# A change to a kernel

A Trainium2 kernel in raw Bass. Each change is traced through the code before it is run; then its result is given, and at the end why.

## The inputs

From the reference program:

~~~python
D_MODEL = 1024
BATCH = 1
SEQ = 2048
DEPTH = 1
D_MIX = D_MODEL
D_POOL = D_MIX // 2
POOL_WINDOWS = (2, 4, 8, 16)
N_POOL_GROUPS = len(POOL_WINDOWS)
POOL_GROUP = D_POOL // N_POOL_GROUPS
D_CONV = D_MIX - D_POOL
CONV_WIDTH = 3
D_PROJ = D_POOL + 3 * D_CONV
N_EXPERTS = 16
N_EXPERT_GROUPS = 4
EXPERTS_PER_GROUP = N_EXPERTS // N_EXPERT_GROUPS
TOP_K = 2
D_EXPERT = D_MODEL // 2
EXPERT_BLOCK = 128
ALPHA = float((2 * DEPTH) ** 0.25)
BETA = float((8 * DEPTH) ** -0.25)
LN_EPS = 1e-5
kernel_name = "hybrid_pool_conv_grouped_moe_deepnorm"
_drawn_inputs = setup_inputs
def setup_inputs(seed: int = 0) -> dict:
    key = jax.random.key(seed)
    ks = jax.random.split(key, 20)
    f32 = jnp.float32
    nrm = lambda k, shape: jax.random.normal(k, shape, f32)
    return {
        "x": nrm(ks[0], (BATCH, SEQ, D_MODEL)),
        "ln_in_g": 1.0 + 0.02 * nrm(ks[1], (D_MODEL,)),
        "ln_in_b": 0.02 * nrm(ks[2], (D_MODEL,)),
        "w_in": nrm(ks[3], (DEPTH, D_MODEL, D_PROJ)) * D_MODEL ** -0.5,
        "pool_w": nrm(ks[4], (DEPTH, N_POOL_GROUPS, POOL_GROUP, POOL_GROUP)) * POOL_GROUP ** -0.5,
        "pool_scale": 1.0 + 0.1 * nrm(ks[5], (DEPTH, D_POOL)),
        "conv_w": nrm(ks[6], (DEPTH, CONV_WIDTH, D_CONV)) * CONV_WIDTH ** -0.5,
        "conv_b": 0.02 * nrm(ks[7], (DEPTH, D_CONV)),
        "w_out": nrm(ks[8], (DEPTH, D_MIX, D_MODEL)) * (D_MIX ** -0.5 * BETA),
        "ln1_g": 1.0 + 0.02 * nrm(ks[9], (DEPTH, D_MODEL)),
        "ln1_b": 0.02 * nrm(ks[10], (DEPTH, D_MODEL)),
        "w_router": nrm(ks[11], (D_MODEL, N_EXPERTS)) * D_MODEL ** -0.5,
        "router_bias": 0.01 * nrm(ks[12], (N_EXPERTS,)),
        "exp_w1": nrm(ks[13], (DEPTH, N_EXPERTS, D_MODEL, D_EXPERT)) * D_MODEL ** -0.5,
        "exp_w3": nrm(ks[14], (DEPTH, N_EXPERTS, D_MODEL, D_EXPERT)) * D_MODEL ** -0.5,
        "exp_w2": nrm(ks[15], (DEPTH, N_EXPERTS, D_EXPERT, D_MODEL)) * (D_EXPERT ** -0.5 * BETA),
        "ln2_g": 1.0 + 0.02 * nrm(ks[16], (DEPTH, D_MODEL)),
        "ln2_b": 0.02 * nrm(ks[17], (DEPTH, D_MODEL)),
    }
def setup_inputs(seed=0):
    import zlib
    import numpy as np
    out = dict(_drawn_inputs(seed))
    spreads = {}
    factors = {}
    for name, (base, spread) in spreads.items():
        noise = np.random.default_rng([zlib.crc32(name.encode()), seed]).standard_normal(out[name].shape)
        drawn = base * np.exp(spread * noise) if base else spread * noise
        out[name] = __import__('jax').numpy.asarray(drawn.astype(out[name].dtype))
    for name, factor in factors.items():
        out[name] = (out[name] * factor).astype(out[name].dtype)
    return out
~~~

## The kernel

This version passes the check below. Parts that the changes do not touch are left out, as marked.

~~~python
from contextlib import ExitStack
import numpy as np
import concourse.bass as bass
import concourse.mybir as mybir
F32 = mybir.dt.float32
F32R = mybir.dt.float32r
F16 = mybir.dt.float16
I32 = mybir.dt.int32
U32 = mybir.dt.uint32
ACT = mybir.ActivationFunctionType
ALU = mybir.AluOpType
AX = mybir.AxisListType
P = 128
SEQ = 2048
D = 1024
KT = D // P
CHUNK = 512
NCH = SEQ // CHUNK
TPC = CHUNK // P
NT = SEQ // P
# ... lines 21 to 24 left out
NE = 16
NEG = 4
EPG = NE // NEG
# ... lines 28 to 36 left out
MU = NCH * CU
# ... lines 38 to 58 left out
def build(nc, x, ln_in_g, ln_in_b, w_in, pool_w, pool_scale, conv_w, conv_b, w_out, ln1_g, ln1_b,
          w_router, router_bias, exp_w1, exp_w3, exp_w2, ln2_g, ln2_b, out):
    h0_dram = nc.dram_tensor("h0_scratch", (SEQ, D), F32).ap()
    h1_dram = nc.dram_tensor("h1_scratch", (SEQ, ROW), F32).ap()
    sum_dram = nc.dram_tensor("sum_scratch", (SEQ, D), F32).ap()
    x_rows, out_rows = x[0], out[0]
    w_in_v = w_in[0].rearrange("(k p) (s g c) -> p k s g c", p=P, s=4, g=NG)
    w_out_v = w_out[0].rearrange("(a b r p) (n c) -> p b n a r c", p=P, a=2, b=2, n=2)
    w1_v = exp_w1[0].rearrange("(g i) (k p) f -> i g p k f", p=P, g=NEG)
    w3_v = exp_w3[0].rearrange("(g i) (k p) f -> i g p k f", p=P, g=NEG)
    w2_v = exp_w2[0].rearrange("(g i) (k p) n -> i g p k n", p=P, g=NEG)
    with ExitStack() as ctx:
        def sb(name, shape, dt=F32):
            return ctx.enter_context(nc.sbuf_tensor(name, shape, dt))
        def sem(name):
            return ctx.enter_context(nc.semaphore(name))
        def aligned(name, to):
            gap = (to - (nc.sbuf_base + 31) // 32 * 32) % PHASE
            if gap:
                sb(name, [P, gap // 4])
        ring_hi = sb("ring_hi", [P, RING, UNIT], F32R)
        ring_hi_end = nc.sbuf_base
        ring_at = ring_hi_end - 4 * RING * UNIT
        ring_lo = sb("ring_lo", [P, RING, UNIT], F32R)
# ... lines 83 to 92 stand in the diff
        lists = sb("lists", [P, 2, COLS], F16)
        seen = sb("seen", [P, NE], F16)
# ... lines 95 to 101 stand in the diff
        arena = sb("arena", [P, ARENA])
        arena_at = nc.sbuf_base - 4 * ARENA
        LOW = ARENA - (EU - 2) * UNIT
        class Place:
            def __init__(self, at=arena_at, end=arena_at + 4 * LOW):
                self.at, self.end = at, end
            def __call__(self, name, shape, dt=F32):
                size = (2 if dt == F16 else 4) * int(np.prod(shape[1:]))
                step = ALIGN if size >= 512 else 32
                self.at = (self.at + step - 1) // step * step
                t = nc.alloc_sbuf_tensor_at(name, shape, dt, offset=self.at)
                self.at += size
                assert self.at <= self.end, (name, self.at - self.end)
                return t
        m = Place(end=arena_at + 4 * ARENA)
        g_1 = m("g_1", [P, D])
        b_1 = m("b_1", [P, D])
        hres = m("hres", [P, TPC, D])
# ... lines 120 to 129 stand in the diff
        b_in = m("b_in", [P, D])
        hrow = m("hrow", [P, 2, D])
        pw_hi = m("pw_hi", [P, NG, P], F32R)
        pw_lo = m("pw_lo", [P, NG, P], F32R)
        vext = m("vext", [P, HIST + CHUNK])
        sum_a = m("sum_a", [P, HIST + CHUNK])
        sum_a_at = m.at - 4 * (HIST + CHUNK)
        sum_b = m("sum_b", [P, HIST + CHUNK])
        sum_b_at = m.at - 4 * (HIST + CHUNK)
        zext = m("zext", [P, CONV_W - 1 + CHUNK])
        cacc = m("cacc", [P, CHUNK])
        vhist = m("vhist", [P, NG, HIST])
        zhist = m("zhist", [P, NG, CONV_W - 1])
        edge = m("edge", [P, NG, HIST])
        cw = m("cw", [P, CONV_W, NG])
        cb = m("cb", [P, NG])
        ps = m("ps", [P, NG])
        pw_raw = h1t[:, 0:NG, :]
        class Routing:
            def __init__(self, c, work, keep, rows, cols):
                n = lambda name: f"{name}_{c}"
                te = [P, TPC, NE]
                self.shift = work(n("shift"), te)
                self.prob = work(n("prob"), te)
                self.sel = work(n("sel"), te)
                self.wins = work(n("wins"), [P, TPC * NEG, EPG, EPG])
# ... lines 156 to 171 left out
                self.code_i = keep(n("code_i"), [P, 2, TPC], I32)
                self.col_i = keep(n("col_i"), [P, 2, TPC], I32)
                self.row_i = keep(n("row_i"), [P, 2, TPC], I32)
# ... lines 175 to 185 left out
        rt = [Routing(0, within("h1t", 4 * D), within("sum_b", ext), within("sum_a", ext), within("h1t", 4 * D)),
# ... lines 187 to 199 left out
        end = r("end", [P, NE])
        over = r("over", [P, NE, NE])
        tb_a = r("tb_a", [P, NBP + 1, NE])
        f_e = r("f_e", [P, NBP + 1])
        f_next = r("f_next", [P, NBP])
        f_same = r("f_same", [P, NBP])
        f_step = r("f_step", [P, NBP])
        f_col = r("f_col", [P, NBP])
        h1t_b = Place(ring_lo_end - 4 * 2 * UNIT, ring_lo_end)("h1t_b", [P, KT, P])
        raw = within("h1t", 4 * D)
        raw_i = raw("raw_i", [P, COLS])
        raw_i2 = raw("raw_i2", [P, P])
        raw_s = raw("raw_s", [P, NE])
        e = Place()
        xt_hi = e("xt_hi", [P, KT, P], F32R)
        xt_lo = e("xt_lo", [P, KT, P], F32R)
        act_a = e("act_a", [P, DE])
        hid = e("hid", [P, DE])
        ht_hi = e("ht_hi", [P, FT, P], F32R)
        ht_lo = e("ht_lo", [P, FT, P], F32R)
        srow = e("srow", [P, D])
        fstats = e("fstats", [P, 2, 6])
# ... lines 222 to 232 stand in the diff
        e = Place(ring_hi_end - 4 * (RING - EU) * UNIT, ring_hi_end)
        g_2 = e("g_2", [P, D])
        b_2 = e("b_2", [P, D])
        rrow = e("rrow", [P, D])
        nrow = e("nrow", [P, D])
        e = Place(ring_lo_end - 4 * (RING - EU) * UNIT, ring_lo_end)
        arow = e("arow", [P, D])
        orow = e("orow", [P, D])
        acc = [ctx.enter_context(nc.psum_tensor(f"acc{i}", [P, 512], F32)) for i in range(4)]
        aux = ctx.enter_context(nc.psum_tensor("aux", [P, 512], F32))
        tp = [ctx.enter_context(nc.psum_tensor(f"tp{i}", [P, 4, P], F32)) for i in range(2)]
        logits = ctx.enter_context(nc.psum_tensor("logits", [P, 512], F32))
        first_banks = [tp, [a[:].rearrange("p (q t) -> p q t", t=P) for a in acc[2:4]], tp, tp]
        last_banks = [tp, [a[:].rearrange("p (q t) -> p q t", t=P) for a in acc[0:2]]]
        ht_v = [a[:, RING1:RING1 + 2, :].rearrange("p u (k t) -> p (u k) t", t=CHUNK) for a in (ring_hi, ring_lo)]
        mix_v = [a[:, RING1 + 2:RING, :].rearrange("p u (k t) -> p (u k) t", t=CHUNK) for a in (ring_hi, ring_lo)]
        s_gin = sem("ln_in_loaded")
        s_const = sem("const_loaded")
        s_cset = sem("const_set")
        s_pw = sem("pool_w_split")
        s_stage = [sem(f"stage{j}_in") for j in range(EU)]
        s_hi = sem("unit_hi")
# ... lines 255 to 288 left out
        s_log = sem("logits_done")
        s_dve = sem("dve_chain")
# ... lines 291 to 301 left out
        s_lst = sem("lists_done")
        s_taken = sem("lists_taken")
        s_gates = sem("gates_ready")
        s_gout = sem("gates_out")
# ... lines 306 to 308 left out
        s_gat = sem("gathered")
# ... lines 310 to 345 left out
        def _(sp):
            def load_mixer(j):
                if j < 8:
                    s0 = 2 if j % 2 == 0 else 0
                    dst = stage[:, j % 2, :].rearrange("p (k s c) -> p k s c", k=KT, s=2)
                    for i in range(2):
                        sp.dma_start(dst[:, :, i], w_in_v[:, :, s0 + i, j // 2, :]).then_inc(s_stage[j % 2], 16)
                else:
                    n, b = divmod(j - 8, 2)
                    dst = stage[:, j % 2, :].rearrange("p (a r c) -> p a r c", a=2, r=2)
                    for i in range(2):
                        sp.dma_start(dst[:, i], w_out_v[:, b, n, i]).then_inc(s_stage[j % 2], 16)
            def x_first(t):
                sp.dma_start(hres[:, t, :], x_rows[t * P:(t + 1) * P, :]).then_inc(s_x0[t], 16)
            x_first(0)
            sp.dma_start(g_in[:], bc(ln_in_g)).then_inc(s_gin, 16)
            sp.dma_start(b_in[:], bc(ln_in_b)).then_inc(s_gin, 16)
            x_first(1)
            for j in range(CU):
                if j >= 2:
                    sp.wait_ge(s_lo, j - 1)
                load_mixer(j)
                if j < 2:
                    x_first(j + 2)
            for c in range(1, NCH):
                for j in range(CU):
                    sp.wait_ge(s_lo, c * CU + j - 1)
                    load_mixer(j)
            def load_expert(ex, j):
                v = (w1_v, w3_v, w2_v)[j // 2]
                kts = v.shape[3] // 2
                src = v[ex // NEG, ex % NEG, :, (j % 2) * kts:(j % 2 + 1) * kts, :]
                dst = staged(j)[:, 0, :].rearrange("p (k c) -> p k c", k=kts)
                sp.dma_start(dst, src).then_inc(s_stage[j], 16)
            for j in (0, 1, 4, 2, 3, 5):
                if j < 2:
                    sp.wait_ge(s_lo, MU - 1 + j)
                elif j == 4:
# ... lines 384 to 393 stand in the diff
                    load_expert(ex, j)
        @block.tensor
        def _(pe):
            def three(dst, w_hi, w_lo, x_hi, x_lo, start, stop):
                nc.tensor.matmul(dst, w_hi, x_hi, start=start, stop=False)
                nc.tensor.matmul(dst, w_hi, x_lo, start=False, stop=False)
                return nc.tensor.matmul(dst, w_lo, x_hi, start=False, stop=stop)
            def unit_cols(slot, lo, n):
                return [a[:, slot, lo:lo + n] for a in (ring_hi, ring_lo)]
            def section(slot, which, bank, cols=slice(0, CHUNK)):
                for k in range(KT):
                    w = unit_cols(slot, (2 * k + which) * P, P)
                    mm = three(acc[bank][:, cols], *w, ht_v[0][:, k, cols], ht_v[1][:, k, cols], k == 0, k == KT - 1)
                return mm
            def first_units():
                for h in range(2):
                    pe.wait_ge(s_trlo, 4 * h + 4)
                    for j in range(2):
                        pe.wait_ge(s_lo, j + 1)
                        for which in range(2):
                            mm = section(j, which, 2 * j + which, slice(h * 2 * P, (h + 1) * 2 * P))
                            if h == 1:
                                mm.then_inc(s_sec[2 * j + which], 1)
# ... lines 417 to 434 left out
            def pool_map(c, g):
# ... lines 436 to 441 left out
                if c >= 2 and g == 0:
                    pe.wait_ge(s_taken, c - 1)
# ... lines 444 to 450 left out
            def route_tile(c, t):
# ... lines 452 to 456 left out
                mm.then_inc(s_log, 1)
            LAST = NCH - 1
            before = logits[:, NT * NE:NT * NE + TPC * NE]
            counts = logits[:, NT * NE + TPC * NE:NT * NE + (TPC + 1) * NE]
            def ranks(c, last=False):
                rm = rt[c].mask
                if c == 0:
                    pe.wait_ge(s_kset, N_SET)
                pe.wait_ge(s_mask, c + 1)
                nc.tensor.matmul(before.rearrange("p (t e) -> p t e", e=NE), ones[:],
                                 seen[:].unsqueeze(1).to_broadcast([P, TPC, NE]), start=True, stop=False)
                for t in range(1, TPC):
                    nc.tensor.matmul(before[:, t * NE:], ones[:], rm[:, 0:TPC - t, :].rearrange("p t e -> p (t e)"),
                                     start=False, stop=False)
                mm = nc.tensor.matmul(before, upper[:], rm[:].rearrange("p t e -> p (t e)"), start=False, stop=True)
                if last:
                    nc.tensor.matmul(counts, ones[:], seen[:], start=True, stop=False)
                    for t in range(TPC):
                        mm = nc.tensor.matmul(counts, ones[:], rm[:, t, :], start=False, stop=t == TPC - 1)
                mm.then_inc(s_pre, 1)
            def list_tiles(c):
                for k in range(2):
                    pe.wait_ge(s_hot, 2 * c + k + 1)
                    for t in range(TPC):
                        mm = nc.tensor.matmul(aux[:, k * COLS:(k + 1) * COLS], rt[c].hot_r[:, k, t, :],
                                              rt[c].hot_c[:, k, t, :], start=t == 0, stop=t == TPC - 1)
                mm.then_inc(s_lst, 1)
            def chunk(c, first, last):
                if first:
                    first_units()
                for j in range(2 if first else 0, 8):
# ... lines 488 to 492 left out
                    for which in range(2):
                        sct = (j % 2) * 2 + which
                        if g == 0 and not first:
# ... lines 496 to 503 left out
                    if not first:
# ... lines 505 to 509 left out
                    for a in range(2):
                        for q in range(2):
                            k = 4 * a + 2 * b + q
                            w = [mix_v[i][:, k, t * P:(t + 1) * P] for i in range(2)]
                            xs = unit_cols(j % RING1, (2 * a + q) * 512, 512)
                            mm = three(acc[t][:], *w, *xs, b == 0 and a == 0 and q == 0, b == 1 and a == 1 and q == 1)
                    if b == 1:
                        mm.then_inc(s_out, 1)
                    return mm
                for j in range(8, 10 if last else CU):
                    n, b = divmod(j - 8, 2)
                    if j == 8:
                        if not last:
                            tr_tile(c + 1, 0)
                        pe.wait_ge(s_mix, (c * NG + 3) * 2)
                    if j == 9:
                        pe.wait_ge(s_mix, (c * NG + 4) * 2)
                    pe.wait_ge(s_lo, c * CU + j + 1)
                    for t in range(TPC):
                        if j == 8:
                            pe.wait_ge(s_free[t], (c + 1) * NG)
                        if j == 10:
                            pe.wait_ge(s_res, c * 2 * TPC + t + 1)
# ... lines 533 to 538 stand in the diff
                        ranks(c - 1)
                    if last and j == 9:
# ... lines 541 to 548 stand in the diff
                        pe.wait_ge(s_res, c * 2 * TPC + t + 1)
                        half(10, t, 1, 0)
                        half(11, t, 1, 1)
            pe.wait_ge(s_cset, 1)
            for t in range(2):
                tr_tile(0, t)
            chunk(0, True, False)
            for c in range(1, NCH - 1):
                chunk(c, False, False)
            chunk(LAST, False, True)
            def h1_last(t):
                pe.wait_ge(s_h1, LAST * TPC + t + 1)
                if t < 2:
                    pe.wait_ge(s_res, NCH * 2 * TPC)
                else:
                    pe.wait_ge(s_h1tc, (LAST * TPC + t - 1) * 2)
                for b in range(2):
                    for q in range(4):
                        k = 4 * b + q
                        mm = nc.tensor.transpose(last_banks[t % 2][b][:, q, :], hres[:, t, k * P:(k + 1) * P], ident[:])
                    mm.then_inc(s_h1t, 1)
            def route_last(t):
                pe.wait_ge(s_h1tc, (LAST * TPC + t + 1) * 2)
# ... lines 572 to 575 left out
                mm.then_inc(s_log, 1)
# ... lines 577 to 581 left out
            ranks(LAST, True)
            list_tiles(LAST)
            def x_tile(b):
                pe.wait_ge(s_gat, b * 16 + 16)
# ... lines 586 to 630 left out
            nb = pe.value_load(nblocks[0:1, 0:1], min_val=NE, max_val=NB)
# ... lines 632 to 648 left out
        def _(act):
# ... lines 650 to 655 left out
            def unit_ahead(c, j, last):
                ja = j + RING1 - 1
                if ja >= CU and last:
# ... lines 659 to 683 left out
            def route_exp(c):
                act.wait_ge(s_ex, c + 1)
                nc.scalar.activation(rt[c].prob[:], rt[c].shift[:], ACT.Exp).then_inc(s_exd, 1)
            def h1t_copy(c, t):
                if c >= 1 and t == 0:
                    act.wait_ge(s_lst, c)
# ... lines 690 to 712 left out
            def chunk(c, first, last):
                for j in range(CU):
                    if j == 9:
                        pool_mix_hi(c, 3)
                    unit_ahead(c, j, last)
                    g = j // 2
                    if first and j == 1:
                        act.wait_ge(s_const, 16 * N_CONST)
                        nc.scalar.copy(pw_hi[:], pw_raw).then_inc(s_pw, 1)
                    if not first and 3 <= j < 7:
                        h1t_copy(c - 1, j - 3)
                    if not first and 4 <= j < 8:
                        alpha_h1(c - 1, j - 4)
                    if not first and 5 <= j < 9:
                        res_load(c, j - 5)
                    if j < 8 and j % 2 == 0:
                        if g > 0:
                            conv_mix_hi(c, g - 1)
                        if not (first and g == 0):
# ... lines 732 to 734 left out
                    if j < 8 and j % 2 == 1:
# ... lines 736 to 738 left out
                        if not (first and g == 0):
# ... lines 740 to 743 left out
                        if not (first and g == 0):
# ... lines 745 to 748 left out
                    if last and j == 9:
                        act.wait_ge(s_used, c * 2 + 1)
                        split_hi_expert(0, 0)
                    if last and j == 10:
                        act.wait_ge(s_out, c * 2 * TPC + TPC)
                        split_hi_expert(0, 1)
                        act.wait_ge(s_sec[3], NCH * NG)
                        split_hi_expert(0, 4)
                    if j == 8:
                        conv_mix_hi(c, 3)
                        if not last:
                            tr_hi(c + 1, 0)
                        if not first:
                            route_exp(c - 1)
                    if 9 <= j and not last:
# ... lines 764 to 772 left out
            for c in range(1, NCH - 1):
                chunk(c, False, False)
            chunk(NCH - 1, False, True)
            act.wait_ge(s_out, NCH * 2 * TPC)
            act.wait_ge(s_lst, NCH - 1)
            for t in range(TPC):
                if t >= 2:
                    split_hi_expert(0, t)
                for b in range(2):
                    act.wait_ge(s_h1t, ((NCH - 1) * TPC + t) * 2 + b + 1)
                    if t >= 2:
                        act.wait_ge(s_log, (NCH - 1) * TPC + t - 1)
                    nc.scalar.copy((h1t, h1t_b)[t % 2][:, 4 * b:4 * b + 4, :], last_banks[t % 2][b][:])\
                        .then_inc(s_h1tc, 1)
            alpha_h1(NCH - 1, 0)
            alpha_h1(NCH - 1, 1)
            route_exp(NCH - 1)
            for t in range(2, TPC):
                alpha_h1(NCH - 1, t)
# ... lines 792 to 796 left out
            def gate_col(b, e_of):
                act.wait_ge(s_gat, b * 16 + 16)
# ... lines 799 to 815 left out
            def turn(b, first):
# ... lines 817 to 819 left out
                if not first:
# ... lines 821 to 832 left out
                if not first:
# ... lines 834 to 839 left out
            for t in range(TPC):
                act.wait_ge(s_ahout[t], 16 * NCH)
            act.wait_ge(s_tab, 1)
            nb = act.value_load(nblocks[0:1, 0:1], min_val=NE, max_val=NB)
# ... lines 844 to 850 left out
            final_scale(act.value_load(nblocks[0:1, 2:3], min_val=NE - 2, max_val=NB - 2))
        @block.vector
        def _(dve):
# ... lines 854 to 859 left out
            def unit_ahead(c, j, last):
                ja = j + RING1 - 1
                if ja >= CU and last:
                    return
                split_lo(ja % 2, c * CU + ja + 1, ja % RING1)
            def norm_stats(rows):
                V.bn_stats(stats[:, 0, :], rows[:, 0:512])
                ch.link(V.bn_stats(stats[:, 1, :], rows[:, 512:1024]))
                carry(dve, s_dve_past)
                ch.link(V.bn_aggr(mv[:], stats[:].rearrange("p a b -> p (a b)")))
                V.tensor_scalar(vareps[:], mv[:, 1:2], EPS, None, ALU.add).then_inc(s_ve, 1)
            def norm_rows(n, rows, g, b, done):
                ch.link(V.scalar_tensor_tensor(out=rows, in0=rows, scalar=mv[:, 0:1], in1=g, op0=ALU.subtract, op1=ALU.mult))
                dve.wait_ge(s_rstd, n + 1)
                V.scalar_tensor_tensor(out=rows, in0=rows, scalar=rstd[:], in1=b, op0=ALU.mult, op1=ALU.add).then_inc(done, 1)
# ... lines 875 to 951 left out
                                       op1=ALU.subtract).then_inc(s_mix, 1)
            def residual(c, n, t):
                if n == 0:
                    if isinstance(c, int) and c == 0:
                        dve.wait_ge(s_h, t + 1)
                    else:
                        dve.wait_ge(s_hres[t], c * 16)
                dve.wait_ge(s_out, c * 2 * TPC + n * TPC + t + 1)
                cols = hres[:, t, n * 512:(n + 1) * 512]
                V.scalar_tensor_tensor(out=cols, in0=cols, scalar=ALPHA, in1=acc[t][:], op0=ALU.mult,
                                       op1=ALU.add).then_inc(s_res, 1)
            def first_expert_lo(j):
                dve.wait_ge(s_ehi[j // 2], j % 2 + 1)
                V.tensor_tensor(ring_lo[:, j:j + 1, :], staged(j), ring_hi[:, j:j + 1, :].bitcast(F32),
                                ALU.subtract).then_inc(s_elo[j // 2], 1)
            def red(out, a, op):
                return V.tensor_reduce(out, a, AX.X, op)
            G4 = [P, TPC, NEG, NEG]
            TG4 = [P, TPC * NEG, EPG, EPG]
            def route_shift(c):
                r = rt[c]
                lg = logits[:, c * TPC * NE:(c + 1) * TPC * NE].rearrange("p (t e) -> p t e", e=NE)
                dve.wait_ge(s_log, (c + 1) * TPC)
# ... lines 975 to 981 stand in the diff
                    dve.wait_ge(s_const, 16 * N_CONST)
                    dve.wait_ge(s_kset, N_SET)
                dve.wait_ge(s_exd, c + 1)
                ch.link(red(r.den[:], r.prob[:], ALU.add))
                ch.link(V.reciprocal(r.den[:], r.den[:]))
                ch.link(V.tensor_tensor(r.prob[:], r.prob[:], r.den[:].unsqueeze(2).to_broadcast(te), ALU.mult))
                ch.link(V.tensor_tensor(r.sel[:], r.prob[:], bias_bc[:].unsqueeze(1).to_broadcast(te), ALU.add))
                sg = r.sel[:].rearrange("p t (g i) -> p (t g) i", i=EPG)
                ch.link(V.tensor_tensor(r.wins[:], sg.unsqueeze(2).to_broadcast(TG4), sg.unsqueeze(3).to_broadcast(TG4),
                                        ALU.is_gt))
                ch.link(V.scalar_tensor_tensor(out=r.wins[:], in0=r.wins[:], scalar=-0.5,
                                               in1=tri[:].unsqueeze(1).to_broadcast(TG4), op0=ALU.add, op1=ALU.mult))
                by_g = lambda a: a[:].rearrange("p t (g i) -> p (t g) i", i=EPG)
# ... lines 995 to 1000 stand in the diff
                ch.link(V.tensor_tensor(r.gwins[:], r.score[:].unsqueeze(2).to_broadcast(G4),
                                        r.score[:].unsqueeze(3).to_broadcast(G4), ALU.is_gt))
                ch.link(V.scalar_tensor_tensor(out=r.gwins[:], in0=r.gwins[:], scalar=-0.5,
                                               in1=tri[:].unsqueeze(1).to_broadcast(G4), op0=ALU.add, op1=ALU.mult))
                red(r.glost[:], r.gwins[:], ALU.add)
                red(r.gwon[:], r.gwins[:].rearrange("p t g h -> p t h g"), ALU.add)
                ch.link(V.tensor_scalar(r.top[:], r.lost[:], 0.0, None, ALU.is_lt))
                ch.link(V.tensor_tensor(r.glost[:], r.glost[:], r.gwon[:], ALU.subtract))
                tgi = lambda a: a[:].rearrange("p t (g i) -> p t g i", i=EPG)
                V.scalar_tensor_tensor(out=tgi(r.mask), in0=r.glost[:].unsqueeze(3).to_broadcast(G4), scalar=-1.0,
                                       in1=tgi(r.top), op0=ALU.is_lt, op1=ALU.mult).then_inc(s_mask, 1)
                dve.wait_ge(s_mask, c + 1)
                ch.link(V.tensor_tensor(r.prob[:], r.prob[:], r.mask[:], ALU.mult))
                ch.link(red(r.gden[:], r.prob[:], ALU.add))
                ch.link(V.reciprocal(r.gden[:], r.gden[:]))
                V.tensor_tensor(r.gates[:].rearrange("p t (i g) -> p t g i", g=NEG), tgi(r.prob),
                                r.gden[:].unsqueeze(2).unsqueeze(3).to_broadcast(G4), ALU.mult).then_inc(s_gates, 1)
            def route_hots(c, last=False):
                r = rt[c]
                before = logits[:, NT * NE:NT * NE + TPC * NE].rearrange("p (t e) -> p t e", e=NE)
                dve.wait_ge(s_pre, c + 1)
                ch.link(V.tensor_tensor(r.code_e[:], before, r.mask[:], ALU.mult))
# ... lines 1023 to 1036 left out
                if not last:
                    ch.link(red(r.inc[:], r.mask[:].rearrange("p t e -> p e t"), ALU.add))
                    ch.mark(V.tensor_tensor(seen[:], seen[:], r.inc[:], ALU.add))
            def take_lists(c):
                dve.wait_ge(s_lst, c + 1)
                flat = lists[:].rearrange("p k c -> p (k c)")
                V.tensor_tensor(flat, flat, aux[:], ALU.add).then_inc(s_taken, 1)
            def chunk(c, first, last):
                n = [TPC if first else (c - 1) * 8 + 2 * TPC]
# ... lines 1046 to 1048 left out
                for j in range(CU):
                    if j == 9:
                        pool_mix_lo(c, 3)
                    if j == 10:
                        for t in range(TPC):
                            residual(c, 0, t)
                            if last and t == 0:
                                route_hots(c - 1)
                        if last:
                            take_lists(c - 1)
                    if j == 8 and not first:
                        route_shift(c - 1)
                    unit_ahead(c, j, last)
# ... lines 1062 to 1066 left out
                    if first and j == 1:
                        dve.wait_ge(s_pw, 1)
                        V.tensor_tensor(pw_lo[:], pw_raw, pw_hi[:].bitcast(F32), ALU.subtract).then_inc(s_pw, 1)
                    if j < 8 and j % 2 == 0:
                        z_rows(c, g)
                        if g > 0:
                            conv_lo(c, g - 1)
                    if j < 8 and j % 2 == 1:
                        if g > 0:
                            pool_mix_lo(c, g - 1)
                        pool_rows(c, g)
                        conv_rows(c, g)
                        pooled_split(c, g)
                        if g == 3 and first:
                            for gg, w in enumerate(WINDOWS):
                                ins = V.memset(edge[:, gg, :], 1.0 / w)
                            ch.link(ins)
                    if not first and j < 4:
                        ln_h1(c - 1, j, nth())
                    if j < 8 and j % 2 == 1:
                        gate_rows(c, g)
                    if not last:
                        if j in (5, 7):
                            ln_h(c + 1, (j - 5) // 2, nth())
                        if j == 8:
# ... lines 1092 to 1104 stand in the diff
                                residual(c, 1, t)
# ... lines 1106 to 1111 stand in the diff
                        if j == 10:
                            first_expert_lo(1)
                            first_expert_lo(4)
                        if j == 11:
                            for t in range(TPC):
                                residual(c, 1, t)
                                ln_h1(c, t, 8 * NCH - TPC + t)
            ln_h(0, 0, 0)
            ln_h(0, 1, 1)
            tr_lo(0, 0)
            split_lo(0, 1, 0)
            ln_h(0, 2, 2)
            split_lo(1, 2, 1)
            ln_h(0, 3, 3)
            tr_lo(0, 2)
            tr_lo(0, 3)
            split_lo(0, 3, 2)
            dve.wait_ge(s_cset, 2)
            for g, w in enumerate(WINDOWS):
                ins = V.tensor_scalar(edge[:, g, :], edge[:, g, :], float(w), None, ALU.min)
            ch.link(ins)
            ch.link(V.reciprocal(edge[:], edge[:]))
            chunk(0, True, False)
            for c in range(1, NCH - 1):
                chunk(c, False, False)
            chunk(NCH - 1, False, True)
# ... lines 1138 to 1143 stand in the diff
                ch.link(V.tensor_tensor(out, a, b, op))
            dve.wait_ge(s_tset, 2)
            tt(cnt[:].rearrange("p (i g) -> p g i", g=NEG),
               logits[:, NT * NE + TPC * NE:NT * NE + (TPC + 1) * NE].rearrange("p (g i) -> p g i", i=EPG),
               iota_e[:].rearrange("p (g i) -> p g i", i=EPG), ALU.subtract)
            tt(over[:], cnt[:].unsqueeze(2).to_broadcast([P, NE, NE]),
               iota_k[:].unsqueeze(1).to_broadcast([P, NE, NE]), ALU.is_gt)
            ch.link(red(nblk[:], over[:], ALU.add))
            ch.link(V.tensor_scalar(nblk[:], nblk[:], 1.0, None, ALU.max))
            ch.link(V.tensor_tensor_scan(end[:], row_1[:], nblk[:], 0.0, ALU.mult, ALU.add))
            dve.wait_ge(s_lst, NCH)
            V.tensor_tensor(gat_now[:], aux[:, 0:1], lists[:, 0, 0:1], ALU.add).then_inc(s_gn, 1)
            tt(whole[:], lists[:].rearrange("p k c -> p (k c)"), aux[:], ALU.add)
            V.tensor_tensor(by_col[:, :, 0], whole[:, 0:COLS], whole[:, COLS:], ALU.min)
            V.tensor_copy(by_col[:, :, 1], whole[:, 0:COLS])
            V.tensor_copy(by_col[:, :, 2], whole[:, COLS:]).then_inc(s_plist, 1)
            B3 = [P, NBP + 1, NE]
            tt(tb_a[:], end[:].unsqueeze(1).to_broadcast(B3), iota_b[:].unsqueeze(2).to_broadcast(B3), ALU.is_le)
            ch.link(red(f_e[:], tb_a[:], ALU.add))
            ch.link(V.tensor_scalar(f_e[:], f_e[:], float(NE - 1), None, ALU.min))
            ch.mark(V.tensor_copy(table[:, 0, :], f_e[:, 0:NBP]))
            tt(f_next[:], f_e[:, 0:NBP], f_e[:, 1:], ALU.not_equal)
            ch.mark(V.tensor_copy(table[:, 1, :], f_next[:]))
# ... lines 1167 to 1173 left out
            ch.mark(V.tensor_copy(nblocks[:, 0:1], end[:, NE - 1:NE]))
            ch.mark(V.tensor_scalar(nblocks[:, 1:2], end[:, NE - 1:NE], -1.0, None, ALU.add))
            ch.link(V.tensor_scalar(nblocks[:, 2:3], end[:, NE - 1:NE], -2.0, None, ALU.add))
            dve.sem_inc(s_tab, 1)
            nb = dve.value_load(nblocks[0:1, 0:1], min_val=NE, max_val=NB)
# ... lines 1179 to 1261 left out
            def turn(b, first, prev=None):
                e_of = dve.value_load(table[0:1, 0, bass.ds(b, 1)], min_val=0, max_val=NE - 1)
                ends = dve.value_load(table[0:1, 1, bass.ds(b, 1)], min_val=0, max_val=1)
                if not first:
# ... lines 1266 to 1273 left out
                if not first:
# ... lines 1275 to 1285 left out
            nb1 = dve.value_load(nblocks[0:1, 1:2], min_val=NE - 1, max_val=NB - 1)
            with dve.Fori(2, nb1) as b:
                turn(b, False)
            turn(nb1, False, dve.value_load(nblocks[0:1, 2:3], min_val=NE - 2, max_val=NB - 2))
            final_last(nb1)
        @block.gpsimd
        def _(pool):
# ... lines 1293 to 1302 left out
            def route_consts():
                ch.mark(G.iota(raw_i[:], pattern=[[1, COLS]], base=0, channel_multiplier=0,
                               allow_small_or_imprecise_dtypes=True))
                ch.mark(G.iota(raw_s[:].rearrange("p (g i) -> p g i", i=EPG), pattern=[[CAP, NEG], [CAP * NEG, EPG]],
# ... lines 1307 to 1314 left out
                G.affine_select(out=tri[:], in_=tri[:], compare_op=ALU.is_gt, fill=0.0, base=0,
                                pattern=[[-1, EPG], [1, EPG]], channel_multiplier=0).then_inc(s_kset, 1)
                G.memset(ones[:], 1.0).then_inc(s_kset, 1)
                G.memset(lists[:], NONE).then_inc(s_kset, 1)
                G.iota(ids[:], pattern=[[P, NT]], base=-SEQ, channel_multiplier=1,
                       allow_small_or_imprecise_dtypes=True).then_inc(s_kset, 1)
            def gates_out(c):
# ... lines 1322 to 1324 left out
                pool.dma_start(rows, rt[c].gates[:]).then_inc(s_gout, 16)
            def inv_root(n):
                pool.wait_ge(s_ve, n + 1)
                G.tensor_tensor(rstd[:], vareps[:], half[:], ALU.pow).then_inc(s_rstd, 1)
            def tile_rows(c, t):
                return bass.ds((c * TPC + t) * P, P)
            def h_norm(c, t, n):
                inv_root(n)
                pool.wait_ge(s_h, c * TPC + t + 1)
                carry(pool, s_pool_past)
                pool.dma_start(h0_dram[tile_rows(c, t), :], hrow[:, t % 2, :]).then_inc(s_h0out[t], 16)
# ... lines 1336 to 1341 left out
                    pool.wait_ge(s_h0out[t + 2], (c - 1) * 16)
                carry(pool, s_pool_past)
                pool.dma_start(hrow[:, t % 2, :], x_rows[tile_rows(c, t), :]).then_inc(s_x[t % 2], 16)
            def h1_norm(c, t, n):
                inv_root(n)
                pool.wait_ge(s_h1, c * TPC + t + 1)
                carry(pool, s_pool_past)
                pool.dma_start(h1_dram[tile_rows(c, t), 0:D], hres[:, t, :]).then_inc(s_h1out[t], 16)
            def chunk(c, first, last):
                n = TPC if first else (c - 1) * 8 + 2 * TPC
                if not last:
                    x_load(c + 1, 0)
                    x_load(c + 1, 1)
                if first:
                    pool.wait_ge(s_pw, 2)
                    route_consts()
                if not first:
                    for t in range(TPC):
                        h1_norm(c - 1, t, n)
                        n = n + 1
                if not last:
                    h_norm(c + 1, 0, n)
                    h_norm(c + 1, 1, n + 1)
# ... lines 1365 to 1373 stand in the diff
            for c in range(1, NCH - 1):
                chunk(c, False, False)
            chunk(NCH - 1, False, True)
            gates_out(NCH - 2)
            for t in range(TPC):
                h1_norm(NCH - 1, t, 8 * NCH - TPC + t)
            pool.wait_ge(s_out, NCH * 2 * TPC)
            G.iota(iota_e[:].rearrange("p (g i) -> p g i", i=EPG), pattern=[[P * CAP, NEG], [P * CAP * NEG, EPG]], base=0,
                   channel_multiplier=0, allow_small_or_imprecise_dtypes=True)
            G.iota(iota_k[:], pattern=[[P, NE]], base=0, channel_multiplier=0, allow_small_or_imprecise_dtypes=True)
            G.iota(iota_b[:], pattern=[[1, NBP + 1]], base=0, channel_multiplier=0,
                   allow_small_or_imprecise_dtypes=True).then_inc(s_tset, 1)
            G.memset(row_1[:], 1.0).then_inc(s_tset, 1)
            G.memset(xg[:], 0.0).then_inc(s_zero, 1)
            gates_out(NCH - 1)
            def index_sums(b):
                if not (isinstance(b, int) and b == 0):
                    pool.wait_ge(s_sgat, b * 16)
                pool.wait_ge(s_seq, b + 1)
                carry(pool, s_pool_past)
                G.tensor_copy(sum_now[:], by_blk[:, bass.ds(b, 1), 0]).then_inc(s_sn, 1)
            def gather_sums(b):
                pool.wait_ge(s_sn, b + 1)
# ... lines 1397 to 1400 left out
                G.indirect_dma_start(srow[:], None, sum_dram, bass.IndirectOffsetOnAxis(ap=sum_now[:, 0:1], axis=0),
                                     bounds_check=SEQ - 1, oob_is_err=False).then_inc(s_sgat, 16)
            def index_put(b):
# ... lines 1404 to 1406 left out
                G.tensor_copy(put_now[:], by_blk[:, bass.ds(b, 1), 1]).then_inc(s_pn, 1)
            def put_sums(b):
# ... lines 1409 to 1411 left out
                G.indirect_dma_start(sum_dram, bass.IndirectOffsetOnAxis(ap=put_now[:, 0:1], axis=0), rrow[:], None,
# ... lines 1413 to 1416 left out
            def final_put(b):
# ... lines 1418 to 1420 left out
                G.tensor_copy(out_now[:], by_blk[:, bass.ds(b, 1), 2]).then_inc(s_on, 1)
# ... lines 1422 to 1426 left out
                G.indirect_dma_start(out_rows, bass.IndirectOffsetOnAxis(ap=out_now[:, 0:1], axis=0), orow[:], None,
                                     bounds_check=SEQ - 1, oob_is_err=False).then_inc(s_store, 16)
            def index_rows(b):
                col = pool.value_load(table[0:1, 2, bass.ds(b, 1)], min_val=0, max_val=COLS - 1)
                G.tensor_copy(by_blk[:, bass.ds(b, 1), :], by_col[:, bass.ds(col, 1), :]).then_inc(s_seq, 1)
                if not (isinstance(b, int) and b == 0):
                    pool.wait_ge(s_gat, b * 16)
                    carry(pool, s_pool_past)
                    G.tensor_copy(gat_now[:], by_col[:, bass.ds(col, 1), 0]).then_inc(s_gn, 1)
            def gather_rows(b):
# ... lines 1437 to 1441 left out
                G.indirect_dma_start(xg[:], None, h1_dram, bass.IndirectOffsetOnAxis(ap=gat_now[:, 0:1], axis=0),
                                     bounds_check=SEQ - 1, oob_is_err=False).then_inc(s_gat, 16)
# ... lines 1444 to 1456 left out
            def last_end(b):
# ... lines 1458 to 1460 left out
                G.tensor_copy(out_now[:], by_blk[:, bass.ds(b, 1), 2]).then_inc(s_on, 1)
# ... lines 1462 to 1464 left out
                G.indirect_dma_start(out_rows, bass.IndirectOffsetOnAxis(ap=out_now[:, 0:1], axis=0), arow[:], None,
# ... lines 1466 to 1468 left out
            for t in range(TPC):
                pool.wait_ge(s_h1out[t], 16 * NCH)
            pool.wait_ge(s_gout, 16 * NCH)
            pool.wait_ge(s_zero, 1)
            gather_rows(0)
            for t in range(TPC):
                pool.wait_ge(s_ahout[t], 16 * NCH)
# ... lines 1476 to 1478 left out
            nb = pool.value_load(nblocks[0:1, 0:1], min_val=NE, max_val=NB)
# ... lines 1480 to 1487 left out
            nb1 = pool.value_load(nblocks[0:1, 1:2], min_val=NE - 1, max_val=NB - 1)
            nb2 = pool.value_load(nblocks[0:1, 2:3], min_val=NE - 2, max_val=NB - 2)
# ... lines 1490 to 1494 left out
            pool.wait_ge(s_gat, nb * 16 + 16)
# ... lines 1496 to 1512 left out
~~~

## The check

Each version is built for the chip and then run in the instruction-level simulator with its race detector on. The run must end, and the outputs must be finite and agree with the reference within bounds. A version can fail by a data race, a semaphore race, a deadlock, NaN or inf, wrong values, a read of memory that it has not written, or a refusal by the build. The simulator fills memory that was never written with NaN and refuses most reads of bytes that still belong to an earlier tile.

## Change 1, to the kernel above

~~~diff
--- before.py
+++ after.py
@@ -83,10 +83,6 @@
         ring_lo_end = nc.sbuf_base
         stage = sb("stage", [P, 2, UNIT])
         ident = sb("ident", [P, P])
-        gat_now = sb("gat_now", [P, 1], U32)
-        sum_now = sb("sum_now", [P, 1], U32)
-        put_now = sb("put_now", [P, 1], U32)
-        out_now = sb("out_now", [P, 1], U32)
         iota_c = sb("iota_c", [P, COLS], F16)
         upper = sb("upper", [P, P], F16)
         ones = sb("ones", [P, P], F16)
@@ -95,7 +91,10 @@
         ids = sb("ids", [P, NT])
         bias_bc = sb("bias_bc", [P, NE])
         tri = sb("tri", [P, EPG, EPG])
-        nblocks = sb("nblocks", [P, 3], I32)
+        stats = sb("stats", [P, 2, 6])
+        mv = sb("mv", [P, 2])
+        vareps = sb("vareps", [P, 1])
+        rstd = sb("rstd", [P, 1])
         half = sb("half", [P, 1])
         ARENA = 15488
         aligned("arena_pad", ring_at)
@@ -120,10 +119,6 @@
         h1t = m("h1t", [P, KT, P])
         h1t_at = m.at - 4 * D
         wr = m("wr", [P, KT, NE])
-        stats = m("stats", [P, 2, 6])
-        mv = m("mv", [P, 2])
-        vareps = m("vareps", [P, 1])
-        rstd = m("rstd", [P, 1])
         assert m.at <= arena_at + 4 * (LOW + UNIT)
         g_in = m("g_in", [P, D])
         g_in_at = m.at - 4 * D
@@ -222,11 +217,16 @@
         fmv = e("fmv", [P, 2])
         fve = e("fve", [P, 1])
         frstd = e("frstd", [P, 1])
+        sum_now = e("sum_now", [P, 1], U32)
+        put_now = e("put_now", [P, 1], U32)
+        out_now = e("out_now", [P, 1], U32)
         e = within("h1t", 4 * D + 4 * KT * NE)
         by_col = e("by_col", [P, COLS, 3], U32)
         by_blk = e("by_blk", [P, NBP, 3], U32)
         table = e("table", [P, 3, NBP], I32)
         gate = e("gate", [P, NBP])
+        gat_now = e("gat_now", [P, 1], U32)
+        nblocks = e("nblocks", [P, 3], I32)
         stage_x = Place(arena_at + 4 * LOW, arena_at + 4 * ARENA)("stage_x", [P, EU - 2, UNIT])
         def staged(j):
             return stage[:, j:j + 1, :] if j < 2 else stage_x[:, (j - 1) % 4:(j - 1) % 4 + 1, :]
@@ -384,10 +384,10 @@
                     sp.wait_ge(s_mix, 2 * NCH * NG)
                     sp.wait_ge(s_pmhi, NCH * NG)
                 elif j == 5:
-                    sp.wait_ge(s_log, NT)
                     sp.wait_ge(s_lst, NCH - 1)
                     sp.wait_ge(s_gout, 16 * (NCH - 1))
                 load_expert(0, j)
+            sp.wait_ge(s_gat, 16)
             for ex in range(1, NE):
                 for j in range(EU):
                     sp.wait_ge(s_elo[j // 2], (ex - 1) * 2 + j % 2 + 1)
@@ -533,6 +533,8 @@
                         mm = half(j, t, n, b)
                         if j == 8 and t == 1:
                             pool_map(c, 3)
+                        if j == 11 and t == 1 and c >= 1:
+                            ranks(c - 1)
                     if b == 0:
                         mm.then_inc(s_used, 1)
                     if last and j == 8:
@@ -541,8 +543,6 @@
                         list_tiles(c - 1)
                     if not last and j < CU - 1:
                         tr_tile(c + 1, j - 7)
-                    if j == 9 and c >= 1 and not last:
-                        ranks(c - 1)
                 if last:
                     pe.wait_ge(s_lo, c * CU + CU)
                     for t in range(TPC):
@@ -975,7 +975,7 @@
                 ch.link(red(r.mx[:], lg, ALU.max))
                 V.tensor_tensor(r.shift[:], lg, r.mx[:].unsqueeze(2).to_broadcast([P, TPC, NE]), ALU.subtract)\
                     .then_inc(s_ex, 1)
-            def route_mask(c):
+            def route_wins(c):
                 r = rt[c]
                 te = [P, TPC, NE]
                 if c == 0:
@@ -995,6 +995,9 @@
                 red(by_g(r.lost), r.wins[:], ALU.add)
                 ch.link(red(by_g(r.won), r.wins[:].rearrange("p q i j -> p q j i"), ALU.add))
                 ch.link(V.tensor_tensor(r.lost[:], r.lost[:], r.won[:], ALU.subtract))
+            def route_mask(c):
+                r = rt[c]
+                by_g = lambda a: a[:].rearrange("p t (g i) -> p (t g) i", i=EPG)
                 ch.link(V.scalar_tensor_tensor(out=r.top[:], in0=r.lost[:], scalar=0.0, in1=r.sel[:], op0=ALU.is_lt,
                                                op1=ALU.mult))
                 ch.link(red(r.score[:].rearrange("p t g -> p (t g)"), by_g(r.top), ALU.add))
@@ -1092,13 +1095,15 @@
                             conv_lo(c, 3)
                             tr_lo(c + 1, 0)
                             if not first:
-                                route_mask(c - 1)
+                                route_wins(c - 1)
                         if j == 9:
                             ln_h(c + 1, 2, nth())
                             tr_lo(c + 1, 1)
                         if j == 10:
                             ln_h(c + 1, 3, nth())
                             tr_lo(c + 1, 2)
+                            if not first:
+                                route_mask(c - 1)
                         if j == 11:
                             tr_lo(c + 1, 3)
                             for t in range(TPC):
@@ -1106,6 +1111,7 @@
                     else:
                         if j == 8:
                             conv_lo(c, 3)
+                            route_wins(c - 1)
                             route_mask(c - 1)
                         if j == 9:
                             first_expert_lo(0)
@@ -1138,6 +1144,7 @@
             first_expert_lo(2)
             first_expert_lo(3)
             route_shift(NCH - 1)
+            route_wins(NCH - 1)
             route_mask(NCH - 1)
             route_hots(NCH - 1, True)
             def tt(out, a, b, op):
@@ -1365,9 +1372,9 @@
                     x_load(c + 1, 2)
                     x_load(c + 1, 3)
                     h_norm(c + 1, 2, n + 2)
+                    h_norm(c + 1, 3, n + 3)
                     if not first:
                         gates_out(c - 1)
-                    h_norm(c + 1, 3, n + 3)
             for t in range(TPC):
                 inv_root(t)
             chunk(0, True, False)
~~~

### Trace

**Step 1. The hunks, in order.**
- `gat_now`, `sum_now`, `put_now`, `out_now` and `nblocks` leave plain SBUF. `stats`, `mv`, `vareps` and `rstd` leave the arena for plain SBUF.
- `sum_now`, `put_now` and `out_now` go behind `frstd` in the low arena. `gat_now` and `nblocks` go behind `gate` in the `h1t`+`wr` bytes.
- SP: unit 5 of expert 0 loses `s_log >= NT`. `s_gat >= 16` appears before expert 1.
- PE: `ranks(c - 1)` moves from after j=9 to j=11, t=1, in middle chunks.
- DVE: `route_mask` splits into `route_wins` (j=8) and `route_mask` (j=10). In the last chunk and the tail they stay adjacent.
- Pool: `gates_out(c - 1)` moves behind `h_norm(c + 1, 3, n + 3)`.

**Step 2. Plain SBUF.** With 32-byte padding, which the expression in `aligned` suggests, five small buffers leave: 5 × 32 = 160 bytes. `stats` is 48 bytes, padded to 64, plus 3 × 32: 160 bytes. The arena base and its pad do not move.

**Step 3. Arena layout.** `w_in` units are 8·2·128 = 2048 words, so UNIT = 2048. `staged` has four extra slots, so EU = 6 and LOW = 15488 − 8192 = 7296 words. `g_1`, `b_1`, `hres`, `h1t` and `wr` take 1024+1024+4096+1024+128 = 7296. Thus `wr` ends exactly at LOW, and `g_in` starts there. `stage_x` slot 0 is words 7296 to 9343, exactly `g_in` and `b_in`. The contents of the mixer layout `m` only shrank.

**Step 4. Does the second list fit in 4608 bytes?** `flat` has 2·COLS columns and is added to `aux[:]` of 512, so COLS = 256 and `by_col` is 3072 bytes. NBP is in left-out lines. 4096/128 + 15 = 47 blocks suggests 48. Then `by_blk` is 576, `table` 576 and `gate` 192, for a sum of 4416. `gat_now` would sit at 4416 and `nblocks` at 4448 to 4460. An ALIGN of 64 or 128 still fits; 256 could push it over. ALIGN is left out, so a small risk stays open.

**Step 5. Who else owns the bytes of `gat_now` and `nblocks`?** They lie past 4096, in `wr`. The last PE reads of `wr` are in the last router tiles, which increment `s_log`. `route_shift(NCH - 1)` waits `s_log` at (c+1)·TPC = 16 on DVE before anything later writes there. The first `gat_now` write also follows `dve.wait_ge(s_lst, NCH)`. The `within("h1t", 4 * D)` scratch stops before `wr`. `nblocks` is written before `sem_inc(s_tab, 1)`, and act waits `s_tab` before its load. The printed low expert buffers end near word 5200, so nothing printed overwrites `nblocks` before the late loads.

**Step 6. The three index tiles in `hres`.** `xt_hi` through `srow` take 5120 words, so `fstats` and the new tiles begin in `hres` tile 3 (words 5120 to 6143). Could a DMA still be reading that tile? Pool waits `s_h1out[t]` and `s_ahout[t]` at 16·NCH for every t before the expert work. `index_sums`, `index_put` and `final_put` write only afterwards. PE transposes of tile 3 precede the logits, lists and gather. Each tile is written by `G.tensor_copy` under its name before its indirect DMA.

**Step 7. Statistics tiles.** `bn_stats` writes `stats`, `bn_aggr` writes `mv`, then `vareps`, and Pool writes `rstd`. Names and semaphores are unchanged, and the bytes no longer alias a staging slot.

**Step 8. The dropped `s_log` wait.** Unit 5 lands in slot 0. The old statistics tiles lived there and were used by the last `ln_h1`; they are gone. The last use of `g_in` and `b_in` is `ln_h(3, 3)` in chunk 2, j=10. SP still waits `s_lst >= 3`, and list 2 follows `s_hot` from DVE in chunk 3, after those reads had fed `s_h` and the transposes. Might chunk 2's routing data alias the slot? Its list matmuls are covered by `s_lst` 3 and its gates DMA by `s_gout` 48. Routing 3's placement is left out. Had it been in slot 0, the old `s_log` 16 wait would have preceded its use too, protecting nothing.

**Step 9. The new `s_gat` wait.** Gather 0 needs `s_h1out`, `s_gout` 64, `s_zero` and the index. Their producers need expert 0 units at most, all issued before this wait. Gather 1's index copy waits `s_gat >= 16`, so only gather 0's increments can meet SP's 16. There is no cycle or ambiguous meeting.

**Step 10. DVE against Pool, c=1.** Pool runs `h_norm(2,2)`, `h_norm(2,3)`, then `gates_out(0)`. DVE at j=10 runs `ln_h(2, 3)`, which waits `s_rstd`, then `tr_lo`, then `route_mask(0)`, which increments `s_gates`. Pool reaches `inv_root` for tile 3 without waiting on gates, so the orders match. For c=2 it is the same. For c=0, `not first` skips all. For the last chunk `gates_out(NCH - 2)` follows the chunk, and `route_mask(2)` is at j=8.

**Step 11. PE against DVE.** `ranks(0)` waits `s_mask >= 1` after halves t=0 and 1 of j=11. DVE's j=10 needs `s_out` of n=0 (PE j=9), transpose tile 2 (PE after j=9), and a ring slot last used by unit 9. None needs PE j=11. PE's transpose of tile 3 after j=10 needs `ln_h(c+1,3)`, which precedes `route_mask`. PE j=11 needs no n=1 residual. No cycle appears. The last chunk's loop ends at j=9 and keeps `ranks(c - 1)` at j=8, so counts are 1, 2, 3, then 4 from the tail. The `s_pre` consumer for middle chunks is in left-out lines.

**Step 12. PSUM in the moved ranks.** `start=True` clears bits over the 2 KiB logits bank, as the Trainium skill's PSUM page states. No logits group is open at j=11: this chunk's router tiles had completed for `route_shift`. The open groups are in `acc`, other banks. DVE's logits reads preceded `s_mask`. The next router tiles need `h1t_copy`, which waits `s_lst >= c`, hence after `route_hots` read `before`. The local `mm` inside `ranks` does not disturb `s_used`, since j=11 has b=1.

**Step 13. Do wins survive j=8 to j=10?** `route_mask` reads `lost`, `sel` and `prob`. For routing 0, `sel` and `prob` are in `h1t`, whose copies by act come at j=3 to 6 and then behind `s_lst`. Between the halves DVE runs norms (`hrow`, `stats`), splits (ring, `ht`, mix) and residuals (`hres`). `sum_a`/`sum_b` rows are written at odd j up to 7. The exact home of `lost`, and routings 1 and 2, are left out; no printed writer collides.

**Step 14. Split names and waits.** `route_mask` redefines `r` and `by_g`; its remaining printed body defines `tgi` and uses no `te` or `sg`. The link after `lost` ends `route_wins`, so the read at j=10 is ordered. The c=0 waits stay in `route_wins`, which runs first. The tail calls both.

**Step 15. Weighing.** No certain fault was found. The riskiest new access is the unit 5 load without `s_log`; it is closed by moving `stats` and its companions out of slot 0, with `sp.wait_ge(s_lst, NCH - 1)` remaining. The residual risks are ALIGN in step 4 and unprinted routing homes. The forecast is a pass.

Verdict before the run: it passes the check (chance of passing: 82 in 100).

### Result

The version failed with a data race.

~~~text
RaceCondition: Single-core race (core 0)
WRITE(stage_x_218) without proper synchronization with prior op READ(mask_2_138) which is DVE instruction #702, but this WRITE is only synchronized with DVE instructions through #701. The current op is SDMA packets on HWDGE queue of SP (qSPDynamicHW) engines 0,1,2,3,4,5,6,7,8,9,10,11,12,13,14,15 (#107 on engine 0).
Prior Instruction I-6387 : DVE TensorReduce out=[dt.float32@inc_2_142_set:[[16, 128], [1, 16]]] in=[dt.float16@mask_2_138_set:[[64, 128], [1, 16], [16, 4]]] op=AluOpType.add axis=AxisListType.X  update:S[dve_chain]++1
Current Instruction I-387 :  SP DMACopy wait:S[gates_out]>=48 out=[dt.float32@stage_x_218_set:[[8192, 128], [1024, 2], [1, 1024]]] in=[dt.float32@in_exp_w2_set+262144:[[1024, 128], [131072, 2], [1, 1024]]] queue=qSPDynamicHW mode=Copy oob_is_err=True cce_op=AluOpType.bypass single_packet=False ant_dge_precooked=True  update:S[stage5_in]+=16
~~~

## Trying a fix

The current op is SP's load of expert 0 unit 5 into `stage_x` slot 0. The prior op, DVE #702, is `red(r.inc[:], r.mask[:]...)` at the end of `route_hots(2)`; routing 2's `mask` lies in that slot. SP waits `s_lst` 3 and `s_gout` 48. `list_tiles(2)` needs only `s_hot`, which `route_hots` raises before this reduce, likely at #701, so the lists can finish while #702 still reads. Dropping `sp.wait_ge(s_log, NT)` exposed this: the last router tiles follow later DVE norms. The repair needs a DVE increment after the reduce and the add into `seen`. `take_lists(2)` gives it: it follows `route_hots(2)`, waits `s_lst` 3 and raises `s_taken` to 3. Waiting for that covers PE's list reads too, without restoring the late router wait. Act's similar `s_lst` wait is followed by `s_h1t`, which DVE's later norms precede.

~~~diff
--- before.py
+++ after.py
@@ -385,5 +385,5 @@
                     sp.wait_ge(s_pmhi, NCH * NG)
                 elif j == 5:
-                    sp.wait_ge(s_lst, NCH - 1)
+                    sp.wait_ge(s_taken, NCH - 1)
                     sp.wait_ge(s_gout, 16 * (NCH - 1))
                 load_expert(0, j)
~~~

`s_taken` reaches 3 only when `take_lists(2)` completes, after DVE #702 and the following add, so the load is ordered behind both. DVE reaches it before `first_expert_lo(1)` and needs no unit 5, so no cycle appears. The count assumes one `take_lists` call each for routings 0 and 1 in left-out lines, which PE's waits for 1 and 2 support. A hidden fault after this load remains possible, in the moved index tiles or the `s_gat` wait. Chance of passing: 84 in 100.

The patched version passed the check.

The run confirms that the `s_taken` wait clears the race and that no later fault fails this check; the patched version was not run on a chip. It cures the fault and keeps the change. Unit 5 gives up the overlap with the tail of `route_hots(2)`, with the calls `residual(3, 0, t)` for t = 1 to 3 that DVE runs next, and with the add in `take_lists(2)`. A new semaphore raised when the last add into `seen` completes would also do, if SP waits for it beside the old `s_lst` wait, which covers PE's list reads. The count of 3 rests partly on left-out calls.

## Why change 1 failed

The rule that decides is that an overwriting DMA must be ordered after the last read of the old bytes on every engine. It comes from the message, and the Trainium skill's architecture page also calls unsynchronised concurrent access to the same memory a real hazard.

Before the change the last router tiles gave that order: they need `ln_h1(3, t)`, which DVE runs at j=11, after `route_hots(c - 1)` at j=10.

Wrong counts could enter `inc`, then `seen`. How often timing would expose it is not run.

The trace in hindsight. Step 8 went wrong. It asked whether chunk 2's routing data alias the slot and answered "Its list matmuls are covered by `s_lst` 3 and its gates DMA by `s_gout` 48". That assumed the matmuls and the DMA were the last users of the data. The block under `if not last:` in `route_hots` was not weighed, although the last chunk calls `route_hots(c - 1)` with the default `last=False`.

The step also judged the removed wait through routing 3 alone, "protecting nothing". That holds for routing 3, since `route_shift` itself waits for `s_log` 16. It fails for routing 2. The two waits kept on unit 5 hinted that routing 2 data lived in that slot.

Step 15 repeated the error: it chose this very access as the riskiest and called it closed, with the `s_lst` wait remaining.

To carry over. When a wait before an overwriting DMA is removed, list every use of the old bytes, reads and writes, on every engine. Check that the remaining waits together follow the last use on each engine, including uses that come after the increment which released another engine.
